# A change to a kernel

A Trainium2 kernel in raw Bass. Each change is traced through the code before it is run; then its result is given, and at the end why.

## The inputs

From the reference program:

~~~python
D_MODEL = 2048
BATCH = 1
SEQ = 256
DEPTH = 1
CTX_LEN = 256
GRID_W = 64
HEAD_DIM = 128
ATT_W = (3 * D_MODEL) // 4
N_Q_HEADS = ATT_W // HEAD_DIM
N_KV_HEADS = 4
Q_PER_KV = N_Q_HEADS // N_KV_HEADS
KV_W = N_KV_HEADS * HEAD_DIM
FNET_W = D_MODEL // 4
N_FNET_GROUPS = 4
FNET_GROUP = FNET_W // N_FNET_GROUPS
ROPE_THETA = 10000.0
ROPE_AXIS_DIM = HEAD_DIM // 2
ROPE_NFREQ = ROPE_AXIS_DIM // 2
Q_BLOCK = 128
EPS = 1e-6
OFF_Q = 0
OFF_K = OFF_Q + ATT_W
OFF_V = OFF_K + KV_W
OFF_ZA = OFF_V + KV_W
OFF_UB = OFF_ZA + ATT_W
OFF_ZB = OFF_UB + FNET_W
OFF_GA = OFF_ZB + FNET_W
OFF_GB = OFF_GA + D_MODEL
IN_W = OFF_GB + D_MODEL
R_ZA = 0
R_UB = OFF_UB - OFF_ZA
R_ZB = OFF_ZB - OFF_ZA
R_GA = OFF_GA - OFF_ZA
R_GB = OFF_GB - OFF_ZA
DEPTH_2 = 2
N_MIXERS = 2
N_SSD_LAYERS = (DEPTH_2 + 1) // 2
N_DSA_LAYERS = DEPTH_2 // 2
DN_ALPHA = (2.0 * DEPTH_2) ** 0.25
DN_BETA = (8.0 * DEPTH_2) ** -0.25
LN_EPS = 1e-5
RMS_EPS = 1e-6
SSD_EXPAND = 2
SSD_D_INNER = SSD_EXPAND * D_MODEL
def setup_inputs(seed=0):
    out = dict(first_inputs(seed))
    for name, value in second_inputs(seed + 1).items():
        if name != "x":
            out[name + "_2"] = value
    return out
def setup_inputs(seed=0):
    import zlib
    import numpy as np
    out = dict(_drawn_inputs(seed))
    spreads = {}
    factors = {'ctx': 3.193,
     'b_ada': 7.295,
     'norm_g': 8.0,
     'q_norm_g': 8.0,
     'k_norm_g': 8.0,
     'final_g': 4.876,
     'ssd_conv_b_2': 5.303,
     'ssd_d_skip_2': 25.742,
     'ssd_norm_g_2': 7.802,
     'dsa_q_norm_g_2': 8.0,
     'dsa_kv_norm_g_2': 8.0}
    for name, (base, spread) in spreads.items():
        noise = np.random.default_rng([zlib.crc32(name.encode()), seed]).standard_normal(out[name].shape)
        drawn = base * np.exp(spread * noise) if base else spread * noise
        out[name] = __import__('jax').numpy.asarray(drawn.astype(out[name].dtype))
    for name, factor in factors.items():
        out[name] = (out[name] * factor).astype(out[name].dtype)
    return out
~~~

## The kernel

This version passes the check below. Parts that the changes do not touch are left out, as marked.

~~~python
from contextlib import ExitStack
import numpy as np
import concourse.bass as bass
from concourse import mybir
F32 = mybir.dt.float32
F32R = mybir.dt.float32r
ALU = mybir.AluOpType
ACT = mybir.ActivationFunctionType
AX_X = mybir.AxisListType.X
ds = bass.ds
P = 128
L = 256
TT = L // P
D = 2048
KD = D // P
CB = 512
# ... lines 17 to 20 left out
ATT_SCALE = DH ** -0.5
COL_Q, COL_K, COL_V, COL_ZA, COL_UB, COL_ZB, COL_GA, COL_GB = 0, 1536, 2048, 2560, 4096, 4608, 5120, 7168
G, R, HD, NS = 8, 8, 64, 128
SSD_IN = 10304
ALPHA = 4.0 ** 0.25
# ... lines 26 to 30 left out
T_ID = 0
T_TRI = T_ID + 128
# ... lines 33 to 39 left out
T_W = T_DFTC + 256
T_TX = T_ROPE
# ... lines 42 to 49 left out
V_W = 374
RAW = 4
SPLIT = 4
HI2 = 4096
# ... lines 54 to 59 stand in the diff
    t[:, T_ID:T_ID + 128] = np.eye(P)
    tri = (i[:, None] <= i[None, :]).astype(np.float32)
    t[:, T_TRI:T_TRI + 384] = np.concatenate([tri, np.ones((P, P)), tri], 1)
    t[:, T_NEG:T_NEG + 128] = np.where(i[None, :] > i[:, None], NEG, 0.0)
# ... lines 64 to 72 left out
        for tt in range(TT):
# ... lines 74 to 90 left out
def tile_list():
    tiles = []
    def blocks(seg, n, per, dmas=1, width=CB):
        for b in range(n):
            for j in range(per):
                tiles.append((seg, b, j, dmas, width))
    blocks("ada", 8, 4)
    blocks("in", 10, 4)
    blocks("gate_a", 4, 4)
    blocks("gate_b", 4, 8)
    blocks("proj", 4, 4)
# ... lines 102 to 109 stand in the diff
    blocks("idx_q", 2, 1)
    blocks("lat_gate", 6, 4)
    for b in range(8):
        tiles.append(("head_q", b, 0, 1, CB))
        tiles.append(("head_kv", b, 0, 4, CB))
    blocks("lat_out", 4, 8)
    return tiles
def build(nc, a, out, acs_dram):
    TILES = tile_list()
    NU = 2 * len(TILES)
    FIRST = {}
# ... lines 121 to 124 left out
    def linear(f, n, step, i):
        if isinstance(i, int):
            return f(n + step * i)
        return f(n) + i * (f(n + step) - f(n))
    def width(unit):
# ... lines 130 to 136 stand in the diff
                    seg == "in" and b in (1, 5, 6, 7, 8, 9))
                BLOCKS.append((seg, "act" if scalar else "dve"))
# ... lines 139 to 144 stand in the diff
        n = BI[seg]
        if isinstance(b, int):
            return freed_count(BLOCKS[n + b][1], n + b)
        return freed_count(BLOCKS[n][1], n) + b
    def ready(seg, b=0):
        per = 2 * (1 + max(t[2] for t in TILES if t[0] == seg))
        return 2 * FIRST[seg] + per + per * b
    with ExitStack() as ctx:
# ... lines 153 to 158 left out
        raw = nc.alloc_sbuf_tensor_at("raw", [P, RAW, 4, CB], F32, offset=at)
# ... lines 160 to 165 left out
        actf = nc.alloc_sbuf_tensor_at("actf", [P, 2 * KD * L], F32, offset=at)
        at += 2 * KD * L * 4
        gated = nc.alloc_sbuf_tensor_at("gated", [P, 2, 32, L], F32R, offset=at)
        gatedf = nc.alloc_sbuf_tensor_at("gatedf", [P, 2 * 32 * L], F32, offset=at)
# ... lines 170 to 173 left out
        side = nc.alloc_sbuf_tensor_at("side", [P, 4096], F32, offset=at)
        at += 4096 * 4
        tables = nc.alloc_sbuf_tensor_at("tables", [P, T_W], F32, offset=at)
# ... lines 177 to 181 left out
        t1 = nc.alloc_sbuf_tensor_at("t1", [P, 256], F32, offset=at)
# ... lines 183 to 185 left out
        sm = nc.alloc_sbuf_tensor_at("sm", [P, 96], F32, offset=at)
        at += 96 * 4
        arena = ctx.enter_context(nc.sbuf_tensor("arena", [P, (at - nc.sbuf_base) // 4], F32))
        ident = tables[:, T_ID:T_ID + 128]
        tx = tables[:, T_TX:T_TX + 1792]
        ps = ctx.enter_context(nc.psum_tensor("ps", [P, 8, 512], F32))
        raw_landed = [sem(f"raw_landed{s}") for s in range(RAW)]
        hi_done = sem("hi_done")
        lo_done = sem("lo_done")
        units_used = sem("units_used")
        act_freed = sem("act_freed")
        dve_freed = sem("dve_freed")
        def tile_source(seg, b, j):
            def rows(w, k0, c0, n=CB, chunks=4):
                return w[k0:k0 + chunks * P, :].rearrange("(c p) n -> p c n", p=P)[:, :, ds(c0, n)]
            k0 = j * 512
# ... lines 202 to 217 left out
            if seg == "out":
                return [(0, 4, rows(a["w_out"], k0, b * CB))]
            if seg == "ssd_x":
                return [(0, 4, rows(a["ssd_w_in_2"], k0, b * CB + 4096))]
            if seg == "ssd_bc":
# ... lines 223 to 228 stand in the diff
                return [(0, 4, rows(a["dsa_w_in_2"], k0, 512, 336))]
            if seg == "idx_q":
                return [(0, 4, rows(a["dsa_w_idx_q_2"], 0, b * CB))]
            if seg == "lat_gate0":
# ... lines 233 to 244 left out
        def each(engine, turns, body):
            body(0)
            if turns > 1:
                with engine.Fori(1, turns) as i:
                    body(i)
# ... lines 250 to 271 left out
        S = {n: sem(n) for n in names}
        block = ctx.enter_context(nc.Block())
        @block.sync
        def _(sp):
            def load(n, b, i=0, step=0):
                seg, _, j, _, w = TILES[n]
                if n >= RAW or not isinstance(i, int):
                    sp.wait_ge(lo_done, 2 * (n - RAW) + 2 + 2 * step * i)
                for c0, c, src in tile_source(seg, b, j):
                    sp.dma_start(raw[:, n % RAW, c0:c0 + c, :w], src).then_inc(raw_landed[n % RAW], 16)
            def segment(seg, per, nblocks):
                n0 = FIRST[seg]
                def two(i):
                    for k in range(2):
                        for j in range(per):
                            load(n0 + k * per + j, 2 * i + k, i, 2 * per)
                each(sp, nblocks // 2, two)
            segment("ada", 4, 8)
            for n in range(FIRST["in"], FIRST["gate_a"]):
                load(n, TILES[n][1])
            segment("gate_a", 4, 4)
            segment("gate_b", 8, 4)
            segment("proj", 4, 4)
# ... lines 295 to 309 stand in the diff
            def heads(i):
                for k in range(2):
                    for j in range(2):
                        load(FIRST["head_q"] + 2 * k + j, 2 * i + k, i, 4)
# ... lines 314 to 316 left out
        def _(e):
            def split(u, i=0, step=0):
                t, h = u // 2, u % 2
                w = width(u)
                if h == 0:
                    e.wait_ge(raw_landed[t % RAW], linear(landed, t, step // 2, i))
                if u >= SPLIT:
                    e.wait_ge(units_used, linear(lambda v: v - SPLIT + 1, u, step, i))
                e.activation(w_hi[:, u % SPLIT, :, :w], raw[:, t % RAW, 2 * h:2 * h + 2, :w],
                             ACT.Copy).then_inc(hi_done, 1)
            def splits(u0, n, i=0, step=0):
                for u in range(u0, u0 + n):
                    if u < NU:
                        split(u, i, step)
            def fixed():
                e.wait_ge(S["small_loaded"], 16 * 13)
            def segment(seg, per, nblocks, epilogue):
                u0 = 2 * FIRST[seg]
                def two(i):
                    for k in range(2):
                        splits(u0 + (k * per * 2) + 4, 2 * per, i, 4 * per)
                        epilogue(2 * i + k, k)
                last_apart(e, seg, nblocks // 2, two)
# ... lines 340 to 408 left out
            for b in range(6):
# ... lines 410 to 412 left out
                if b in (0, 2, 3, 4):
                    for tt in range(4 if b == 0 else 2):
                        bank = tt if b == 0 else (0 if b % 2 == 0 else 2) + tt
# ... lines 416 to 437 left out
            def kv_turn(kv):
                def ahead(m):
                    if isinstance(kv, int):
                        split(u0 + 48 + 8 * kv + m)
                    else:
                        split(u0 + 48 + m, kv, 8)
                def exps(j):
                    e.wait_ge(S["max_ready"], 3 * kv + j + 1)
                    e.wait_ge(S["probs_turned"], 3 * kv + j)
                    for tt in range(2):
                        e.activation(probs[:, tt * 512:(tt + 1) * 512], ps[:, 4 + tt, :], ACT.Exp,
                                     bias=sm[:, 58 + tt:59 + tt], scale=ATT_SCALE,
# ... lines 450 to 453 left out
                def high(j):
# ... lines 455 to 532 left out
            def conv_silu(dst, nb, b):
                for n in range(2):
# ... lines 535 to 539 left out
                    e.activation(dst[:, n * 512:(n + 1) * 512], tx[:, n * 512:(n + 1) * 512],
                                 ACT.Silu).then_inc(S["conv_silu"], 1)
            def x_tokens(b, k):
                e.wait_ge(S["xt_turned"], b + 1)
                fixed()
                e.activation(gatedf[:, ds(1024 * b, 1024)].rearrange("p (b c) -> p b c", b=2),
                             ps[:, 4 + 2 * k:6 + 2 * k, :], ACT.Copy).then_inc(S["xt_copied"], 1)
# ... lines 547 to 556 left out
            def conv_bc(i):
                for k in range(2):
# ... lines 559 to 564 left out
                    conv_silu(side[:, ds(b * 1024, 1024)], 8, b)
            each(e, 2, conv_bc)
            def dt_splits(u0):
# ... lines 568 to 574 stand in the diff
                e.activation(tx[0:64, 512:768], tx[0:64, 256:512], ACT.Exp, scale=-1.0).then_inc(S["dt_act"], 1)
                splits(u0 + 1, 1)
# ... lines 577 to 604 stand in the diff
                    e.wait_ge(S["acs_staged"], g + 1)
                    e.wait_ge(S["y_mm"], g)
                for h in range(4 * n, 4 * n + 4):
                    for tt in range(2):
                        o = h * 384 + tt * 256
                        w = 256 - tt * 128
                        ins = e.activation(ex[:, o:o + w], rb[:, h * 256 + tt * 128:h * 256 + 256], ACT.Relu,
                                           scale=-1.0, bias=sm[:, 76 + tt * 8 + h:77 + tt * 8 + h])
                ins.then_inc(S["diff_ready"], 1)
# ... lines 614 to 654 stand in the diff
                e.wait_ge(rstd, 1)
                for q in range(4):
                    for n in range(2):
                        piece = x[:, n, q * 512:(q + 1) * 512]
                        e.activation(piece, piece, ACT.Identity, scale=sm[:, 44 + n:45 + n],
                                     bias=sm[:, 46 + n:47 + n]).then_inc(act_sem, 1)
# ... lines 661 to 664 left out
            e.wait_ge(units_used, ready("lat_q"))
            for n in range(2):
                e.activation(tx[:, n * 512:(n + 1) * 512], ps[:, n, :], ACT.Copy).then_inc(act_freed if n == 1 else S["half_read"], 1)
            splits(u0 + 12, 8)
            e.wait_ge(units_used, ready("lat_kv"))
            for n in range(2):
                e.activation(tx[:, 1024 + n * 336:1360 + n * 336], ps[:, 2 + n, 0:336], ACT.Copy).then_inc(act_freed if n == 1 else S["half_read"], 1)
            e.wait_ge(act_freed, freed("lat_kv"))
            lats = [tx[:, 0:512], tx[:, 512:1024], tx[:, 1024:1280], tx[:, 1360:1616]]
            for n, v in enumerate(lats):
                if n:
                    e.wait_ge(S["lat_sq"], n)
                e.activation(t0[:, 0:512 if n < 2 else 256], v, ACT.Square, accum_out=sm[:, 32 + n:33 + n]).then_inc(S["lat_sq"], 1)
            def gate_silu(seg, first):
                def go(b, k):
                    e.wait_ge(units_used, ready(seg, b))
# ... lines 681 to 715 left out
            def heads_turn(t, k, ahead, i, softmax=True, project=True):
# ... lines 717 to 730 left out
                def high(h):
# ... lines 732 to 775 left out
        def _(e):
            def split(u, i=0, step=0):
                t, h = u // 2, u % 2
                w = width(u)
                e.wait_ge(hi_done, linear(lambda v: v + 1, u, step, i))
                e.tensor_tensor(w_lo[:, u % SPLIT, :, :w], raw[:, t % RAW, 2 * h:2 * h + 2, :w],
                                w_hi[:, u % SPLIT, :, :w].bitcast(F32), ALU.subtract).then_inc(lo_done, 1)
            def splits(u0, n, i=0, step=0):
                for u in range(u0, u0 + n):
                    if u < NU:
                        split(u, i, step)
            def segment(seg, per, nblocks, epilogue):
                u0 = 2 * FIRST[seg]
                def two(i):
                    for k in range(2):
                        splits(u0 + (k * per * 2) + 4, 2 * per, i, 4 * per)
                        epilogue(2 * i + k, k)
                last_apart(e, seg, nblocks // 2, two)
# ... lines 794 to 909 left out
                def ahead(m):
                    if isinstance(kv, int):
                        split(u0 + 48 + 8 * kv + m)
                    else:
                        split(u0 + 48 + m, kv, 8)
# ... lines 915 to 1055 left out
            def dt_splits(u0):
                def step(ins):
                    ins.then_inc(S["dt_step"], 1)
                e.wait_ge(S["dt_act"], 1)
                step(e.scalar_tensor_tensor(out=mag, in0=y, scalar=-1.0, in1=y, op0=ALU.mult, op1=ALU.max))
                splits(u0, 1)
                e.wait_ge(S["dt_act"], 3)
# ... lines 1063 to 1071 left out
                e.wait_ge(S["dt_act"], 4)
# ... lines 1073 to 1077 left out
                splits(u0 + 3, 1)
                e.wait_ge(S["dt_step"], 8)
                step(e.tensor_scalar(adt, dt, sm[0:64, 66:67], -1.0, ALU.mult, ALU.mult))
                e.wait_ge(S["dt_step"], 9)
# ... lines 1082 to 1176 stand in the diff
                    for tt in range(2):
                        v = x[:, tt, ds(512 * b, 512)]
                        e.scalar_tensor_tensor(out=v, in0=v, scalar=ALPHA, in1=ps[:, 2 * k + tt, :], op0=ALU.mult,
                                               op1=ALU.add).then_inc(dve_freed if tt else S[name], 1)
                return go
            def layer_norm(dve, stats, act_sem, rstd, rows):
# ... lines 1183 to 1186 left out
                e.tensor_scalar(sm[:, 38:40], sm[:, 33:37:2], LN_EPS, None, ALU.add).then_inc(stats, 1)
# ... lines 1188 to 1192 left out
                e.wait_ge(rows, 32)
                for q in range(4):
# ... lines 1195 to 1198 left out
                    for n in range(2):
                        e.wait_ge(dve, 11 + 4 * q + n + 1)
                        v = x[:, n, q * 512:(q + 1) * 512]
                        e.tensor_tensor(v, v, side[:, D + q * 512:D + (q + 1) * 512], ALU.add).then_inc(dve, 1)
# ... lines 1203 to 1219 left out
            for c in range(6):
                bank, o = (4 + c // 2, (c % 2) * 256) if c < 4 else (6, (c - 4) * 256)
# ... lines 1222 to 1232 left out
            bias = side[:, 3456:3840]
# ... lines 1234 to 1338 left out
            add = residual("lat_out", "half_read")
# ... lines 1340 to 1345 left out
        def _(e):
            def fixed():
                e.wait_ge(S["small_loaded"], 16 * 13)
            def bc(dst, src, done):
                e.dma_start(dst, src.partition_broadcast(P)).then_inc(done, 16)
# ... lines 1351 to 1362 left out
            e.wait_ge(act_freed, freed("in", 1))
# ... lines 1364 to 1367 left out
            bc(side[:, D:2 * D], a["final_g"], S["final_loaded"])
            e.wait_ge(dve_freed, freed("out", 3))
            e.wait_ge(S["out_step"], 8)
            bc(t0[:, 384:448], a["ssd_d_skip_2"], S["rows_loaded"])
# ... lines 1372 to 1388 stand in the diff
                              t1[:, 0:128].rearrange("p (t h) -> p t h", t=2)[:, :, ds(8 * g, 8)]).then_inc(S["acs_staged"], 1)
                e.wait_ge(S["cb_ready"], g)
                fixed()
                e.tensor_copy(tx[:, 1024:1280], side[:, ds(256 * g, 256)]).then_inc(S["b_staged"], 1)
                e.wait_ge(S["y_lo"], 4 * g)
                fixed()
                e.tensor_copy(sm[:, 72:76], vec[:, ds(4 * g + V_SSDG, 4)]).then_inc(S["g_staged"], 1)
            each(e, G, stage_scan)
            e.wait_ge(S["cb_ready"], G)
# ... lines 1398 to 1400 left out
            e.wait_ge(units_used, 2 * FIRST["lat_out"])
# ... lines 1402 to 1409 left out
        def _(e):
            def unit(u, i, step, body):
                e.wait_ge(lo_done, linear(lambda v: v + 1, u, step, i))
                for c in range(2):
                    last = body(c, u % SPLIT)
                last.then_inc(units_used, 1)
            def tokens_out(banks, left, kc, slot, c, first, last, w=CB):
                for bank, (hi, lo) in zip(banks, left):
                    e.matmul(ps[:, bank, :w], hi, w_hi[:, slot, c, :w], start=first, stop=False)
                    e.matmul(ps[:, bank, :w], hi, w_lo[:, slot, c, :w], start=False, stop=False)
                    ins = e.matmul(ps[:, bank, :w], lo, w_hi[:, slot, c, :w], start=False, stop=last)
                return ins
# ... lines 1422 to 1430 left out
            def tok(src, kc, tt):
                return src[:, 0, kc, tt * P:(tt + 1) * P], src[:, 1, kc, tt * P:(tt + 1) * P]
            def gemm(u0, n, src, bank, by_token, i=0, step=0, w=CB, kc0=0, starts=True, ends=True, after=None):
                for m in range(n):
                    def body(c, slot, m=m):
                        kc = kc0 + 2 * m + c
                        if after is not None and kc % 4 == 0:
                            e.wait_ge(after, kc // 4 + 1)
                        first, last = starts and m == 0 and c == 0, ends and m == n - 1 and c == 1
                        if by_token:
                            return tokens_out((bank, bank + 1), (tok(src, kc, 0), tok(src, kc, 1)), kc, slot, c, first, last, w)
                        return features_out(bank, src[:, 0, kc, :], src[:, 1, kc, :], slot, c, first, last)
                    unit(u0 + m, i, step, body)
            def pair_free(n, i=0):
                for sem_, who in ((act_freed, "act"), (dve_freed, "dve")):
                    if n >= 2 and isinstance(i, int) and freed_count(who, n + 2 * i - 2):
                        e.wait_ge(sem_, freed_count(who, n + 2 * i - 2))
            def segment(seg, per, nblocks, body):
                n0 = BI[seg]
                who = BLOCKS[n0][1]
# ... lines 1451 to 1476 left out
            def modulation(b, k, i, u0, step, cols=cols, bank=0, m0=0, n=8):
                for m in range(m0, m0 + n):
                    def body(c, slot, m=m):
                        kc = 2 * m + c
                        e.matmul(ps[:, bank + 2 * k, :], cols[:, kc, :], w_hi[:, slot, c, :], start=kc == 0, stop=False)
                        return e.matmul(ps[:, bank + 2 * k, :], cols[:, kc, :], w_lo[:, slot, c, :], start=False, stop=kc == 15)
# ... lines 1483 to 1523 left out
                        def body(c, slot, m=m, b=b):
                            kc = 2 * m + c
                            return tokens_out([4 * b + t for t in range(4)],
                                              [tok(act, kc, 0), tok(act, kc, 1), tok(gated, kc, 0), tok(gated, kc, 1)],
                                              kc, slot, c, kc == 0, kc == 15)
# ... lines 1529 to 1643 left out
            e.wait_ge(act_freed, freed("gate_b", 3))
# ... lines 1645 to 1649 left out
            e.wait_ge(dve_freed, freed("proj", 3))
# ... lines 1651 to 1659 left out
                    if q >= 2:
                        e.wait_ge(low_done, q - 1)
                    turn4(lambda c, tt: x[:, tt, c * P:(c + 1) * P], q, 4 + 2 * (q % 2)).then_inc(done, 1)
# ... lines 1663 to 1679 stand in the diff
                e.wait_ge(S["xt_copied"], b)
                for fc in range(4):
                    for tt in range(2):
# ... lines 1683 to 1692 left out
            def bc_block(b, k, i, u0, step):
# ... lines 1694 to 1696 left out
                gemm(u0 + 4, 4, act, 2 * k, False, i, step, kc0=8, starts=False)
            segment("ssd_x", 4, 8, x_block)
            segment("ssd_bc", 4, 4, bc_block)
# ... lines 1700 to 1765 stand in the diff
            gemm(u0, 8, act, 0, True, after=S["x3_lo"])
            pair_free(BI["lat_kv"])
            gemm(u0 + 8, 8, act, 2, True, w=336)
# ... lines 1769 to 1789 left out
            e.wait_ge(act_freed, freed("idx_q", 1))
            for h in range(16):
# ... lines 1792 to 1795 left out
                bank = 4 + h % 4
# ... lines 1797 to 1901 left out
    acs = nc.dram_tensor("acs_dram", (64, L), F32, kind="Internal").ap()
# ... lines 1903 to 1905 left out
~~~

## The check

Each version is built for the chip and then run in the instruction-level simulator with its race detector on. The run must end, and the outputs must be finite and agree with the reference within bounds. A version can fail by a data race, a semaphore race, a deadlock, NaN or inf, wrong values, a read of memory that it has not written, or a refusal by the build. The simulator fills memory that was never written with NaN and refuses most reads of bytes that still belong to an earlier tile. The race detector takes semaphore waits and drains, with what follows from them, as order. Queue order serves between TensorE's matmuls and transposes, except in the row-tile case below; on another engine it does not order a compute instruction's write after an earlier compute instruction's read, whatever the distance. It also counts as data races, when nothing orders them, two engines on one PSUM bank and 32-partition quadrant, reads included; two matmuls from different row tiles of one tiling mode into one bank and quadrant; and two Pool instructions in which different Q7 cores both read or both write the same 16 partitions, the cores being counted from each operand's start partition. A wait on an engine's compute instruction covers its earlier compute instructions. Most reads of SBUF or PSUM bytes last written under another tensor's name are refused, padding included.

## Change 1, to the kernel above

~~~diff
--- before.py
+++ after.py
@@ -54,6 +54,10 @@
 LO = 8192
 LO2 = 12288
 SPARE = 14336
+ZS = LO
+EX = LO + 2048
+RB = LO + 5120
+YL = 28
 def make_tables():
     t = np.zeros((P, T_W), np.float32)
     i = np.arange(P)
@@ -102,8 +106,9 @@
     blocks("out", 4, 4)
     blocks("ssd_x", 8, 4)
     blocks("ssd_bc", 4, 4)
-    blocks("ssd_z", 8, 4)
-    blocks("ssd_out", 32, 1)
+    blocks("ssd_z", 2, 4)
+    blocks("ssd_zo", 6, 8)
+    blocks("ssd_out", 8, 1)
     blocks("lat_q", 1, 4)
     blocks("lat_kv", 1, 4, 1, 336)
     blocks("lat_gate0", 2, 4)
@@ -130,7 +135,11 @@
         return TILES[unit // 2][4]
     BLOCKS = []
     for seg, _, _, _, _ in TILES:
-        if seg not in ("head_q", "head_kv") and all(seg != s for s, _ in BLOCKS):
+        if seg == "ssd_zo" and all(seg != s for s, _ in BLOCKS):
+            for _ in range(6):
+                BLOCKS.append((seg, "act"))
+                BLOCKS.extend([(seg, "dve")] * 4)
+        elif seg not in ("head_q", "head_kv") and all(seg != s for s, _ in BLOCKS):
             nb = 1 + max(t[1] for t in TILES if t[0] == seg)
             for b in range(nb):
                 scalar = seg in ("gate_a", "gate_b", "ssd_z", "lat_q", "lat_kv", "lat_gate0", "idx_q", "lat_gate") or (
@@ -139,6 +148,12 @@
     BI = {}
     for n, (seg, _) in enumerate(BLOCKS):
         BI.setdefault(seg, n)
+    Z_FREED = sum(1 for seg, who in BLOCKS[:BI["ssd_z"]] if who == "act")
+    OUT_FREED = sum(1 for seg, who in BLOCKS[:BI["ssd_z"]] if who == "dve")
+    def z_freed(b):
+        return Z_FREED + 1 + b
+    def out_freed(n):
+        return OUT_FREED + 1 + n
     def freed_count(engine, n):
         return sum(1 for _, who in BLOCKS[:n + 1] if who == engine)
     def freed(seg, b=0):
@@ -223,6 +238,8 @@
                 return [(0, 4, rows(a["ssd_w_in_2"], k0, b * CB + 8192))]
             if seg == "ssd_z":
                 return [(0, 4, rows(a["ssd_w_in_2"], k0, b * CB))]
+            if seg == "ssd_zo" and j < 4:
+                return [(0, 4, rows(a["ssd_w_in_2"], k0, b * CB + 2 * CB))]
             if seg == "lat_q":
                 return [(0, 4, rows(a["dsa_w_in_2"], k0, 0))]
             if seg == "lat_kv":
@@ -295,15 +312,21 @@
             segment("out", 4, 4)
             segment("ssd_x", 4, 8)
             segment("ssd_bc", 4, 4)
-            segment("ssd_z", 4, 8)
-            def out_group(g):
+            segment("ssd_z", 4, 2)
+            def out_tile(n, g, t, i, step):
                 w = a["ssd_w_out_2"].rearrange("(g c p) n -> p g c n", p=P, c=4)
+                sp.wait_ge(lo_done, 2 * (n - RAW) + 2 + 2 * step * i)
+                sp.dma_start(raw[:, n % RAW:n % RAW + 1, :, :],
+                             w[:, ds(g, 1), :, t * CB:(t + 1) * CB]).then_inc(raw_landed[n % RAW], 16)
+            def scan_loads(i):
+                n0 = FIRST["ssd_zo"]
+                for j in range(4):
+                    load(n0 + j, i, i, 8)
                 for t in range(4):
-                    n = FIRST["ssd_out"] + t
-                    sp.wait_ge(lo_done, 2 * (n - RAW) + 2 + 8 * g)
-                    sp.dma_start(raw[:, n % RAW:n % RAW + 1, :, :],
-                                 w[:, ds(g, 1), :, t * CB:(t + 1) * CB]).then_inc(raw_landed[n % RAW], 16)
-            each(sp, G, out_group)
+                    out_tile(n0 + 4 + t, i, t, i, 8)
+            each(sp, 6, scan_loads)
+            for t in range(8):
+                out_tile(FIRST["ssd_out"] + t, 6 + t // 4, t % 4, 0, 0)
             for n in range(FIRST["lat_q"], FIRST["lat_gate"]):
                 load(n, TILES[n][1])
             segment("lat_gate", 4, 6)
@@ -568,7 +591,7 @@
                 e.wait_ge(S["rows_loaded"], 16 * 5)
                 e.wait_ge(S["conv_silu"], 24)
                 e.wait_ge(S["dt_mm"], 1)
-                e.activation(tx[0:64, 0:256], ps[0:64, 4, 0:256], ACT.Identity, bias=sm[0:64, 65:66]).then_inc(S["dt_act"], 1)
+                e.activation(tx[0:64, 0:256], ps[0:64, 6, 0:256], ACT.Identity, bias=sm[0:64, 65:66]).then_inc(S["dt_act"], 1)
                 e.activation(sm[0:64, 66:67], sm[0:64, 64:65], ACT.Exp).then_inc(S["dt_act"], 1)
                 splits(u0, 1)
                 e.wait_ge(S["dt_step"], 1)
@@ -577,28 +600,16 @@
                 e.wait_ge(S["dt_step"], 2)
                 e.activation(tx[0:64, 1024:1280], tx[0:64, 768:1024], ACT.Ln).then_inc(S["dt_act"], 1)
                 splits(u0 + 2, 6)
-            def z_two(i):
-                for k in range(2):
-                    ahead = 2 * FIRST["ssd_z"] + 8 * k + 4
-                    if k == 0 and isinstance(i, int):
-                        dt_splits(ahead)
-                    elif isinstance(i, int):
-                        splits(ahead, 4)
-                        e.activation(x[:, :, :], x[:, :, :], ACT.Copy, scale=ALPHA).then_inc(S["x_scaled"], 1)
-                        splits(ahead + 4, 4)
-                    else:
-                        splits(ahead, 8, i, 16)
-                    b = 2 * i + k
-                    e.wait_ge(units_used, ready("ssd_z", b))
-                    for n in range(2):
-                        fixed()
-                        e.activation(gatedf[:, ds(b * 1024 + LO + n * 512, 512)], ps[:, 2 * k + n, :],
-                                     ACT.Silu).then_inc(act_freed if n == 1 else S["half_read"], 1)
-            each(e, 4, z_two)
-            ex = actf[:, 1024:4096]
-            rb = actf[:, 5120:7168]
+            Z0 = 2 * FIRST["ssd_z"]
+            ZO = 2 * FIRST["ssd_zo"]
             U0 = 2 * FIRST["ssd_out"]
-            e.wait_ge(units_used, ready("ssd_z", 7))
+            ex = gatedf[:, EX:EX + 3072]
+            rb = gatedf[:, RB:RB + 2048]
+            def z_silu(k, used):
+                e.wait_ge(units_used, used)
+                for n in range(2):
+                    e.activation(gatedf[:, ZS + k * 1024 + n * 512:ZS + k * 1024 + (n + 1) * 512], ps[:, 4 + n, :],
+                                 ACT.Silu).then_inc(act_freed if n == 1 else S["half_read"], 1)
             def decay(g, n):
                 if n == 0:
                     e.wait_ge(S["r_loaded"], 16 * g + 16)
@@ -614,41 +625,72 @@
                 e.wait_ge(S["diff_ready"], 2 * g + n + 1)
                 part = ex[:, n * 1536:(n + 1) * 1536]
                 e.activation(part, part, ACT.Exp, scale=-1.0).then_inc(S["decay_ready"], 1)
-            def scan_turn(g):
-                def ahead(m):
-                    if not isinstance(g, int) or g > 0:
-                        split(U0 - 8 + m, g, 8)
-                decay(g, 1)
-                for m in range(4, 8):
-                    ahead(m)
+            def y_squares(g):
                 e.wait_ge(S["y_step"], 4 * g + 2)
                 for n in range(2):
                     if n == 1:
                         e.wait_ge(S["y_act"], 3 * g + 1)
-                    e.activation(ps[:, 7, :], tx[:, n * 512:(n + 1) * 512], ACT.Square,
+                    e.activation(ps[:, 6 + n, :], tx[:, n * 512:(n + 1) * 512], ACT.Square,
                                  accum_out=sm[:, 32 + n:33 + n]).then_inc(S["y_act"], 1)
-                ahead(8)
+            def y_root(g):
                 e.wait_ge(S["y_step"], 4 * g + 3)
                 e.activation(sm[:, 40:42], sm[:, 36:38], ACT.Sqrt).then_inc(S["y_act"], 1)
+            def y_scale(g):
                 e.wait_ge(S["y_step"], 4 * g + 4)
                 for n in range(2):
                     part = tx[:, n * 512:(n + 1) * 512]
                     e.activation(part, part, ACT.Copy, scale=sm[:, 44 + n:45 + n]).then_inc(S["y_ready"], 1)
-                ahead(9)
+            def y_high(g, o=0):
                 e.wait_ge(S["g_staged"], g + 1)
                 for c in range(4):
                     if c % 2 == 0:
                         e.wait_ge(S["y_turned"], 2 * g + 1 + c // 2)
-                    e.activation(act[:, 0, c, :], ps[:, 5 + c // 2, (c % 2) * 256:(c % 2) * 256 + 256], ACT.Copy,
+                    e.activation(gated[:, 0, o + c, :], ps[:, 6 + c // 2, (c % 2) * 256:(c % 2) * 256 + 256], ACT.Copy,
                                  scale=sm[:, 72 + c:73 + c]).then_inc(S["y_hi"], 1)
-                ahead(10)
-                ahead(11)
-                if not isinstance(g, int) or g < G - 1:
-                    decay(g + 1, 0)
+            dt_splits(Z0 + 4)
+            z_silu(0, ready("ssd_z", 0))
+            splits(Z0 + 12, 4)
             decay(0, 0)
-            each(e, G - 1, scan_turn)
-            scan_turn(G - 1)
-            splits(U0 + 60, 8)
+            e.activation(x[:, :, :], x[:, :, :], ACT.Copy, scale=ALPHA).then_inc(S["x_scaled"], 1)
+            splits(Z0 + 16, 2)
+            decay(0, 1)
+            splits(Z0 + 18, 2)
+            z_silu(1, ready("ssd_z", 1))
+            y_squares(0)
+            y_root(0)
+            y_scale(0)
+            decay(1, 0)
+            decay(1, 1)
+            def scan_turn(g, k, i):
+                def ahead(m, n=1):
+                    splits(ZO + 16 * k + m, n, i, 32)
+                ahead(4, 4)
+                y_high(g - 1)
+                ahead(8, 4)
+                z_silu(k, ZO + 16 * k + 8 + 32 * i)
+                y_squares(g)
+                ahead(12)
+                y_root(g)
+                ahead(13)
+                y_scale(g)
+                ahead(14)
+                decay(g + 1, 0)
+                ahead(15)
+                ahead(16)
+                decay(g + 1, 1)
+                ahead(17, 3)
+            def scan_two(i):
+                scan_turn(2 * i + 1, 0, i)
+                scan_turn(2 * i + 2, 1, i)
+            each(e, 3, scan_two)
+            y_high(6)
+            splits(U0 + 4, 2)
+            y_squares(7)
+            y_root(7)
+            y_scale(7)
+            splits(U0 + 6, 4)
+            y_high(7, 4)
+            splits(U0 + 10, 10)
             def layer_norm(stats, act_sem, rstd):
                 e.wait_ge(stats, 1)
                 e.activation(sm[:, 40:42], sm[:, 38:40], ACT.Sqrt).then_inc(act_sem, 1)
@@ -1082,95 +1124,124 @@
                 step(e.tensor_tensor_scan(acs, dd, adt, 0.0, ALU.mult, ALU.add))
                 splits(u0 + 4, 4)
                 e.wait_ge(S["dt_turned"], 1)
-                e.tensor_copy(t1[:, :], ps[:, 5, 0:256]).then_inc(S["dt_ready"], 1)
-            def z_two(i):
-                for k in range(2):
-                    ahead = 2 * FIRST["ssd_z"] + 8 * k + 4
-                    if k == 0 and isinstance(i, int):
-                        dt_splits(ahead)
-                    else:
-                        splits(ahead, 8, i, 16)
-            each(e, 4, z_two)
-            e.wait_ge(act_freed, freed("ssd_z", 7))
-            e.wait_ge(units_used, ready("ssd_z", 7))
-            e.wait_ge(S["xt_copied"], 8)
-            e.wait_ge(S["x_scaled"], 1)
-            e.wait_ge(S["acs_stored"], 16)
-            ex = actf[:, 1024:4096]
-            xdt = actf[:, 7168:8192]
+                e.tensor_copy(t1[:, :], ps[:, 7, 0:256]).then_inc(S["dt_ready"], 1)
+            Z0 = 2 * FIRST["ssd_z"]
+            ZO = 2 * FIRST["ssd_zo"]
+            U0 = 2 * FIRST["ssd_out"]
+            ex = gatedf[:, EX:EX + 3072]
             cbm = t0[:, 0:384]
-            U0 = 2 * FIRST["ssd_out"]
-            def add_out(t, g):
-                n = 4 * g - 4 + t
-                e.wait_ge(units_used, ready("ssd_out", n))
-                e.wait_ge(dve_freed, freed("ssd_out", n - 4))
-                v = x[:, :, t * 512:(t + 1) * 512]
-                e.tensor_tensor(v, ps[:, 2 * (t % 2):2 * (t % 2) + 2, :], v, ALU.add).then_inc(dve_freed, 1)
-            def scan_turn(g):
-                def ahead(m):
-                    if not isinstance(g, int):
-                        split(U0 - 8 + m, g, 8)
-                def add(t):
-                    if not isinstance(g, int):
-                        add_out(t, g)
-                def masked(n):
-                    e.wait_ge(S["decay_ready"], 2 * g + n + 1)
-                    v = ex[:, n * 1536:(n + 1) * 1536].rearrange("p (h l) -> p h l", h=4)
-                    e.tensor_tensor(v, v, cbm.unsqueeze(1).to_broadcast([P, 4, 384]), ALU.mult).then_inc(S["m_ready"], 1)
+            yb = tx[:, 0:1024]
+            def masked(g, n):
+                if n == 0:
+                    e.wait_ge(S["cb_ready"], g + 1)
+                    e.wait_ge(S["m_ready"], 2 * g)
+                    e.tensor_tensor(cbm, ps[:, 0, 0:384], tables[:, T_TRI:T_TRI + 384], ALU.mult).then_inc(S["cb_masked"], 1)
+                    e.wait_ge(S["cb_masked"], g + 1)
+                e.wait_ge(S["decay_ready"], 2 * g + n + 1)
+                v = ex[:, n * 1536:(n + 1) * 1536].rearrange("p (h l) -> p h l", h=4)
+                e.tensor_tensor(v, v, cbm.unsqueeze(1).to_broadcast([P, 4, 384]), ALU.mult).then_inc(S["m_ready"], 1)
+            def weighted(g):
                 v = gatedf[:, ds(1024 * g, 1024)].rearrange("p (t h d) -> p t h d", t=2, d=HD)
-                yb = tx[:, 0:1024]
                 dt = t1[:, 128:256].rearrange("p (t h) -> p t h", t=2)
-                e.wait_ge(S["y_mm"], g)
-                e.tensor_tensor(xdt.rearrange("p (t h d) -> p t h d", t=2, d=HD), v,
-                                dt[:, :, ds(8 * g, 8)].unsqueeze(3).to_broadcast([P, 2, R, HD]),
-                                ALU.mult).then_inc(S["xdt_step"], 1)
-                e.wait_ge(S["cb_ready"], g + 1)
-                e.wait_ge(S["m_ready"], 2 * g)
-                e.tensor_tensor(cbm, ps[:, 4, 0:384], tables[:, T_TRI:T_TRI + 384], ALU.mult).then_inc(S["cb_masked"], 1)
-                e.wait_ge(S["cb_masked"], g + 1)
-                masked(0)
-                masked(1)
-                ahead(4)
-                ahead(5)
                 e.wait_ge(S["y_turned"], 2 * g)
                 e.tensor_tensor(yb.rearrange("p (t h d) -> p t h d", t=2, d=HD), v,
                                 t0[:, ds(8 * g + 384, 8)].unsqueeze(1).unsqueeze(3).to_broadcast([P, 2, R, HD]),
                                 ALU.mult).then_inc(S["xdt_step"], 1)
-                add(0)
-                ahead(6)
-                ahead(7)
-                add(1)
+                e.wait_ge(S["xdt_step"], 2 * g + 1)
+                e.tensor_tensor(v, v, dt[:, :, ds(8 * g, 8)].unsqueeze(3).to_broadcast([P, 2, R, HD]),
+                                ALU.mult).then_inc(S["xdt_step"], 1)
+            def y_gated(g, k):
                 e.wait_ge(S["y_mm"], g + 1)
-                e.wait_ge(S["xdt_step"], 2 * g + 2)
-                e.tensor_tensor(yb.rearrange("p (b c) -> p b c", b=2), ps[:, 5:7, :], yb.rearrange("p (b c) -> p b c", b=2),
+                e.tensor_tensor(yb.rearrange("p (b c) -> p b c", b=2), ps[:, 6:8, :], yb.rearrange("p (b c) -> p b c", b=2),
                                 ALU.add).then_inc(S["y_step"], 1)
                 e.wait_ge(S["y_step"], 4 * g + 1)
-                e.tensor_tensor(yb, yb, gatedf[:, ds(1024 * g + LO, 1024)], ALU.mult).then_inc(S["y_step"], 1)
-                ahead(8)
+                e.wait_ge(act_freed, z_freed(g))
+                e.tensor_tensor(yb, yb, gatedf[:, ZS + k * 1024:ZS + (k + 1) * 1024], ALU.mult).then_inc(S["y_step"], 1)
+            def y_mean(g):
                 e.wait_ge(S["y_act"], 3 * g + 2)
                 e.tensor_scalar(sm[:, 36:38], sm[:, 32:34], 1.0 / 512, EPS, ALU.mult, ALU.add).then_inc(S["y_step"], 1)
+            def y_rstd(g):
                 e.wait_ge(S["y_act"], 3 * g + 3)
                 e.reciprocal(sm[:, 44:46], sm[:, 40:42]).then_inc(S["y_step"], 1)
-                ahead(9)
-                add(2)
+            def y_low(g, oh=0, o=YL):
                 for c in range(4):
                     if c % 2 == 0:
                         e.wait_ge(S["y_hi"], 4 * g + 2 + c)
-                    e.scalar_tensor_tensor(out=act[:, 1, c, :], in0=ps[:, 5 + c // 2, (c % 2) * 256:(c % 2) * 256 + 256],
-                                           scalar=sm[:, 72 + c:73 + c], in1=act[:, 0, c, :].bitcast(F32),
+                    e.scalar_tensor_tensor(out=gated[:, 1, o + c, :],
+                                           in0=ps[:, 6 + c // 2, (c % 2) * 256:(c % 2) * 256 + 256],
+                                           scalar=sm[:, 72 + c:73 + c], in1=gated[:, 0, oh + c, :].bitcast(F32),
                                            op0=ALU.mult, op1=ALU.subtract).then_inc(S["y_lo"], 1)
-                ahead(10)
-                ahead(11)
+            dt_splits(Z0 + 4)
+            splits(Z0 + 12, 8)
+            e.wait_ge(S["xt_copied"], 8)
+            e.wait_ge(S["acs_stored"], 16)
+            masked(0, 0)
+            masked(0, 1)
+            weighted(0)
+            y_gated(0, 0)
+            y_mean(0)
+            y_rstd(0)
+            e.wait_ge(S["x_scaled"], 1)
+            def scan_turn(g, k, i):
+                def ahead(m, n=1):
+                    splits(ZO + 16 * k + m, n, i, 32)
+                def add(t):
+                    e.wait_ge(units_used, ZO + 16 * k + 10 + 2 * t + 32 * i)
+                    e.wait_ge(dve_freed, out_freed(4 * g - 8 + t))
+                    v = x[:, :, t * 512:(t + 1) * 512]
+                    e.tensor_tensor(v, ps[:, 2 * (t % 2):2 * (t % 2) + 2, :], v, ALU.add).then_inc(dve_freed, 1)
+                masked(g, 0)
+                masked(g, 1)
+                ahead(4, 4)
+                weighted(g)
+                y_low(g - 1)
+                ahead(8, 4)
+                y_gated(g, (k + 1) % 2)
+                ahead(12)
+                y_mean(g)
+                ahead(13)
+                add(0)
+                y_rstd(g)
+                ahead(14, 2)
+                add(1)
+                ahead(16, 2)
+                add(2)
+                ahead(18, 2)
                 add(3)
-            each(e, G, scan_turn)
+            def scan_two(i):
+                scan_turn(2 * i + 1, 0, i)
+                scan_turn(2 * i + 2, 1, i)
+            each(e, 3, scan_two)
+            def add_last(n):
+                t = n % 4
+                e.wait_ge(units_used, U0 + 2 * (n - 24) + 2)
+                e.wait_ge(dve_freed, out_freed(n - 4))
+                v = x[:, :, t * 512:(t + 1) * 512]
+                e.tensor_tensor(v, ps[:, 2 * (t % 2):2 * (t % 2) + 2, :], v, ALU.add).then_inc(dve_freed, 1)
+            masked(7, 0)
+            masked(7, 1)
+            weighted(7)
+            y_low(6)
+            splits(U0 + 4, 2)
+            y_gated(7, 1)
+            y_mean(7)
+            add_last(24)
+            y_rstd(7)
+            splits(U0 + 6, 2)
+            add_last(25)
+            splits(U0 + 8, 2)
+            add_last(26)
+            y_low(7, 4, 0)
+            splits(U0 + 10, 2)
+            add_last(27)
             def piece_stats(q, seg, b, dve):
-                e.wait_ge(dve_freed, freed(seg, b))
+                e.wait_ge(dve_freed, freed(seg, b) if seg != "ssd_out" else out_freed(24 + b))
                 for n in range(2):
                     e.bn_stats(t0[:, n * 24 + q * 6:n * 24 + q * 6 + 6], x[:, n, q * 512:(q + 1) * 512]).then_inc(dve, 1)
             for t in range(4):
-                splits(U0 + 60 + 2 * t, 2)
-                add_out(t, G)
-                piece_stats(t, "ssd_out", 28 + t, S["ln_dve"])
+                splits(U0 + 12 + 2 * t, 2)
+                add_last(28 + t)
+                piece_stats(t, "ssd_out", 4 + t, S["ln_dve"])
             def residual(seg, name):
                 def go(b, k):
                     e.wait_ge(units_used, ready(seg, b))
@@ -1372,17 +1443,17 @@
             e.dma_start(sm[0:64, 64:65], a["ssd_a_log_2"].rearrange("(h o) -> h o", o=1)).then_inc(S["rows_loaded"], 16)
             e.dma_start(sm[0:64, 65:66], a["ssd_dt_bias_2"].rearrange("(h o) -> h o", o=1)).then_inc(S["rows_loaded"], 16)
             for n in range(2):
-                e.dma_start(gatedf[:, LO + 4096 + n * 512:LO + 4608 + n * 512].rearrange("p (c h) -> p c h", c=8),
+                e.dma_start(gatedf[:, LO + YL * 256 + n * 512:LO + YL * 256 + (n + 1) * 512].rearrange("p (c h) -> p c h", c=8),
                             a["ssd_w_in_2"][n * 1024:(n + 1) * 1024, 10240:10304].rearrange("(c p) h -> p c h", p=P)
                             ).then_inc(S["rows_loaded"], 16)
             e.wait_ge(S["dt_step"], 10)
             e.dma_start(acs_dram, tx[0:64, 256:512]).then_inc(S["acs_stored"], 16)
             e.wait_ge(S["acs_stored"], 16)
-            e.wait_ge(units_used, ready("ssd_z", 7))
-            e.wait_ge(S["conv_silu"], 24)
+            e.wait_ge(S["dt_ready"], 1)
+            e.wait_ge(S["xt_copied"], 8)
             def stage_scan(g):
                 e.wait_ge(S["diff_ready"], 2 * g)
-                e.dma_start(actf[:, 5120:7168], acs_dram[ds(8 * g, 8), :].rearrange("h l -> (h l)").partition_broadcast(P)
+                e.dma_start(gatedf[:, RB:RB + 2048], acs_dram[ds(8 * g, 8), :].rearrange("h l -> (h l)").partition_broadcast(P)
                             ).then_inc(S["r_loaded"], 16)
                 fixed()
                 e.tensor_copy(sm[:, 76:92].rearrange("p (t h) -> p t h", t=2),
@@ -1663,17 +1734,17 @@
             e.wait_ge(S["gate_ready"], 1)
             turn_x(S["normed2"], 2, 2, S["x2_lo"], S["x2_turned"])
             def dt_product():
-                w = gatedf[:, LO + 4096:LO + 5120]
+                w = gatedf[:, LO + YL * 256:LO + YL * 256 + 1024]
                 for kc in range(KD):
                     for v in range(2):
-                        ins = e.matmul(ps[0:64, 4, 0:256], w[:, kc * 64:(kc + 1) * 64], act[:, v, kc, :].bitcast(F32),
+                        ins = e.matmul(ps[0:64, 6, 0:256], w[:, kc * 64:(kc + 1) * 64], act[:, v, kc, :].bitcast(F32),
                                        start=kc == 0 and v == 0, stop=kc == KD - 1 and v == 1)
                 ins.then_inc(S["dt_mm"], 1)
             def turn_dt():
                 e.wait_ge(S["dt_step"], 10)
                 for n in range(4):
                     o = (256, 384, 1536, 1664)[n]
-                    ins = e.transpose(ps[:, 5, n * 64:(n + 1) * 64], tx[0:64, o:o + P], ident[0:64, 0:64])
+                    ins = e.transpose(ps[:, 7, n * 64:(n + 1) * 64], tx[0:64, o:o + P], ident[0:64, 0:64])
                 ins.then_inc(S["dt_turned"], 1)
             def turn_group(b, k):
                 e.wait_ge(S["conv_silu"], 2 * b + 2)
@@ -1700,66 +1771,85 @@
             e.wait_ge(S["rows_loaded"], 16 * 5)
             e.wait_ge(S["xt_copied"], 8)
             dt_product()
-            def z_block(b, k, i, u0, step):
-                gemm(u0, 8, act, 2 * k, True, i, step)
-                if k == 0 and isinstance(i, int):
-                    turn_dt()
-            segment("ssd_z", 4, 8, z_block)
-            ex = actf[:, 1024:4096]
+            Z0 = 2 * FIRST["ssd_z"]
+            ZO = 2 * FIRST["ssd_zo"]
+            U0 = 2 * FIRST["ssd_out"]
+            ex = gatedf[:, EX:EX + 3072]
             bst = tx[:, 1024:1280]
-            xdt = actf[:, 7168:8192]
-            U0 = 2 * FIRST["ssd_out"]
-            e.wait_ge(act_freed, freed("ssd_z", 7))
-            def out_tile(t, g):
-                n = 4 * g - 4 + t
-                e.wait_ge(dve_freed, freed("ssd_out", n - 2))
-                bank = 2 * (t % 2)
-                for m in range(2):
-                    def body(c, slot, m=m):
-                        kc = 2 * m + c
-                        return tokens_out((bank, bank + 1), (tok(act, kc, 0), tok(act, kc, 1)), kc, slot, c, kc == 0, kc == 3)
-                    if t == 0:
-                        e.wait_ge(S["y_lo"], 4 * g - 2 + 2 * m)
-                    if isinstance(g, int):
-                        unit(U0 - 8 + 8 * g + 2 * t + m, 0, 0, body)
-                    else:
-                        unit(U0 - 8 + 2 * t + m, g, 8, body)
-            def scan_turn(g):
-                later = not isinstance(g, int)
+            def group_products(g):
                 e.wait_ge(S["b_staged"], g + 1)
                 e.wait_ge(S["cb_masked"], g)
-                e.matmul(ps[:, 4, 0:256], bst[:, 0:P], side[:, ds(256 * g + 2048, 256)], start=True, stop=True)
-                e.matmul(ps[:, 4, 256:384], bst[:, P:2 * P], side[:, ds(256 * g + 2048 + P, P)],
+                e.matmul(ps[:, 0, 0:256], bst[:, 0:P], side[:, ds(256 * g + 2048, 256)], start=True, stop=True)
+                e.matmul(ps[:, 0, 256:384], bst[:, P:2 * P], side[:, ds(256 * g + 2048 + P, P)],
                          start=True, stop=True).then_inc(S["cb_ready"], 1)
-                if later:
-                    out_tile(0, g)
-                    out_tile(1, g)
-                e.wait_ge(S["xdt_step"], 2 * g + 1)
+            def y_product(g):
+                e.wait_ge(S["xdt_step"], 2 * g + 2)
                 e.wait_ge(S["y_lo"], 4 * g)
+                xdt = gatedf[:, ds(1024 * g, 1024)]
                 for n in range(2):
                     e.wait_ge(S["m_ready"], 2 * g + n + 1)
                     for h in range(4 * n, 4 * n + 4):
                         cs = slice(h * HD, (h + 1) * HD)
                         m = ex[:, h * 384:(h + 1) * 384]
-                        e.matmul(ps[:, 5, cs], m[:, 0:128], xdt[:, h * HD:(h + 1) * HD], start=True, stop=True)
-                        e.matmul(ps[:, 6, cs], m[:, 128:256], xdt[:, h * HD:(h + 1) * HD], start=True, stop=False)
-                        ins = e.matmul(ps[:, 6, cs], m[:, 256:384], xdt[:, 512 + h * HD:512 + (h + 1) * HD],
-                                       start=False, stop=True)
+                        x0, x1 = xdt[:, h * HD:(h + 1) * HD], xdt[:, 512 + h * HD:512 + (h + 1) * HD]
+                        e.matmul(ps[:, 6, cs], m[:, 0:128], x0, start=True, stop=True)
+                        e.matmul(ps[:, 7, cs], m[:, 128:256], x0, start=True, stop=False)
+                        ins = e.matmul(ps[:, 7, cs], m[:, 256:384], x1, start=False, stop=True)
                 ins.then_inc(S["y_mm"], 1)
-                if later:
-                    out_tile(2, g)
-                    out_tile(3, g)
+            def y_turn(g):
                 e.wait_ge(S["y_ready"], 2 * g + 2)
                 for c in range(4):
                     for tt in range(2):
                         o = tt * 512 + c * P
-                        ins = e.transpose(ps[:, 5 + c // 2, (c % 2) * 256 + tt * P:(c % 2) * 256 + (tt + 1) * P],
+                        ins = e.transpose(ps[:, 6 + c // 2, (c % 2) * 256 + tt * P:(c % 2) * 256 + (tt + 1) * P],
                                           tx[:, o:o + P], ident)
                     if c % 2 == 1:
                         ins.then_inc(S["y_turned"], 1)
-            each(e, G, scan_turn)
+            def out_tile(t, g, u0, i, step, high=0, low=YL):
+                n = 4 * g + t
+                e.wait_ge(dve_freed, out_freed(n - 2))
+                bank = 2 * (t % 2)
+                for m in range(2):
+                    def body(c, slot, m=m):
+                        kc = 2 * m + c
+                        left = [(gated[:, 0, high + kc, tt * P:(tt + 1) * P],
+                                 gated[:, 1, low + kc, tt * P:(tt + 1) * P]) for tt in range(2)]
+                        return tokens_out((bank, bank + 1), left, kc, slot, c, kc == 0, kc == 3)
+                    if t == 0:
+                        e.wait_ge(S["y_lo"], 4 * g + 2 + 2 * m)
+                    unit(u0 + 2 * t + m, i, step, body)
+            pair_free(BI["ssd_z"])
+            gemm(Z0, 8, act, 4, True)
+            turn_dt()
+            group_products(0)
+            e.wait_ge(act_freed, z_freed(0))
+            gemm(Z0 + 8, 8, act, 4, True)
+            y_product(0)
+            def scan_turn(g, k, i):
+                u0 = ZO + 16 * k
+                e.wait_ge(dve_freed, out_freed(4 * g - 6))
+                group_products(g)
+                e.wait_ge(act_freed, z_freed(g))
+                gemm(u0, 4, act, 4, True, i, 32, ends=False)
+                y_turn(g - 1)
+                gemm(u0 + 4, 4, act, 4, True, i, 32, kc0=8, starts=False)
+                y_product(g)
+                for t in range(4):
+                    out_tile(t, g - 1, u0 + 8, i, 32)
+            def scan_two(i):
+                scan_turn(2 * i + 1, 0, i)
+                scan_turn(2 * i + 2, 1, i)
+            each(e, 3, scan_two)
+            e.wait_ge(dve_freed, out_freed(22))
+            group_products(7)
+            y_turn(6)
+            y_product(7)
+            for t in range(3):
+                out_tile(t, 6, U0, 0, 0)
+            y_turn(7)
+            out_tile(3, 6, U0, 0, 0)
             for t in range(4):
-                out_tile(t, G)
+                out_tile(t, 7, U0 + 8, 0, 0, 4, 0)
             turn_x(S["ln_dve"], 15, 4, S["x3_lo"], S["x3_turned"])
             u0 = 2 * FIRST["lat_q"]
             pair_free(BI["lat_q"])
~~~

### Trace

1. Hunks in order.
   - Constants place ZS, EX, RB and YL in gated's low plane.
   - The tile list becomes ssd_z 2x4, ssd_zo 6x8, ssd_out 8.
   - BLOCKS adds six times (act, four dve), with `z_freed` and `out_freed`.
   - `tile_source` gains ssd_zo, and SP loads z and out tiles alternately.
   - ACT: dt moves to bank 6, z_silu to banks 4,5, and the scan is pipelined by one group.
   - DVE: dt turn in bank 7, in-place xdt, y in banks 6,7, adds one group late.
   - Pool: dt weights at YL, r rows at RB, new waits.
   - PE: cb in bank 0, z in 4,5, y in 6,7, out tiles in 0..3.

2. Space in gatedf (16384 floats). ZS is 8192..10240, EX 10240..13312, RB 13312..15360, YL 8192+7168=15360..16384. They are disjoint and end exactly at the end. The x groups fill 0..8192. No new allocation.

3. Tile and unit numbers. ZO=Z0+16 and U0=ZO+96. SP trip i loads z columns `b * CB + 2 * CB`, group i+2 (2 to 7), then out rows of group i. Turn g=i+1 needs z of g+1 and out of g-1, which matches. The wait `2 * (n - RAW) + 2 + 2 * step * i` gives +16 per trip, eight tiles. The last eight tiles use groups 6 and 7 with step 0. Counts agree.

4. Splits. ACT: Z0+4..11, 12..15, 16,17, 18,19, so up to ZO+3. Each turn covers offsets 4..19: 4+4+1+1+1+1+1+3=16. DVE: 4+4+1+1+2+2+2=16. Tail ACT: 2+4+10 reaches U0+19. Tail DVE: 2+2+2+2+8 reaches U0+19. The old end was 64+3 and the new one is 16+3, so the following segment starts alike.

5. Free counts. Act blocks: 2+6=8, as before. Dve: 24+8=32, as before. `add(t)` adds n=4g-4+t and waits out_freed(4g-8+t), which is n-4. `add_last(24)` waits U0+2 and `add_last(28)` U0+10; both match units. `piece_stats` with b=4+t waits out_freed(28+t).

6. Does bank 0 collide between cb and out tiles? Before `group_products(g)` PE waits out_freed(4g-6), the t=2 tile of group g-2, the last bank-0 reader. For g=1 this is OUT_FREED-1, already met. At g=0, `pair_free(BI["ssd_z"])` covers the bc block in banks 0,1. Out tile 0 then waits y_lo 4g-2, incremented by DVE after `masked(g, 0)` read bank 0. Out tile 1 of group 0 waits out_freed(-1)=OUT_FREED, covering the last bc block in 2,3. Closed.

7. Banks 4,5. Each z gemm waits z_freed of the previous group, incremented after the second half is read. The first gemm follows xt_copied 8. The final `turn_x` uses 4..7 after ln_dve, and DVE passed z_freed(7) in `y_gated(7, 1)`. Interleaved y_turn writes 6,7 only, so the open accumulation in 4,5 keeps its bits; the Trainium skill's PSUM page confines a first_mm clear to its own bank.

8. Banks 6,7. dt_product follows xt_copied 8. y_product(0) follows ACT's dt read through z_freed(0), and DVE's bank 7 copy through m_ready. Then: y_mm, DVE add, y_step 4g+2, ACT Square into 6+n, y_ready, transposes, y_turned by bank, y_hi pairs, y_lo. y_product(g) waits y_lo 4g. Every pair of engines on a bank has a wait between; ACT reads 6 while PE writes 7, which are different banks.

9. Is x overwritten too early? y_high(0) writes floats 0..1024, xdt of group 0, after y_turned 1, hence after y_product(0). For g>=1 xdt starts at 1024. y_high(7,4) takes 1024..2048, group 1, long used. y_high(g-1) over the previous high parts: ACT's split of offset 19 waited for all 16 units of the former turn. y_low follows through y_hi. y_low(7,4,0) takes 8192..9216, z slot 0, last read by y_gated(6); y_step 26, ACT, y_act and DVE's later wait order it. out_tile(3,6) still reads [0,0..3] and [1,28..31], both untouched.

10. z slots. Group 0 slot 0, group 1 slot 1. Turn g=1,k=0 fills slot 0 with group 2 and reads slot 1. Turn 6,k=1 fills slot 1 with group 7 and reads slot 0. The reader two groups back is covered by `y_squares`' wait for y_step. Good.

11. Names. ex, rb, xdt and z are written and read under gatedf; y halves under gated, PE included. The dt weights are written and read as gatedf at one offset. No crossed read appears.

12. In-place weighting: yb reads v, then `xdt_step >= 2g+1` precedes the write of v, and PE waits 2g+2. yb's overwrite waits y_turned 2g. For g=0 acs_stored and dt_turned protect tx[256:512]. t1's write reaches `weighted` through dt_ready, Pool, b_staged and cb_ready.

13. Removed Pool waits: conv_silu 24 is inside ACT's dt_splits, then dt_act, DVE, dt_ready. The units_used wait protected act, now only read here. RB's previous PE reads ended before the kept `freed("out", 3)`.

14. Startup deadlock? DVE's `splits(Z0 + 12, 8)` ends at Z0+19, so needs PE's second z gemm finished. PE reaches it after group_products(0), which needs only b_staged 1 from Pool (dt_ready, already given) and z_freed(0). ACT's decay(0,*) needs only Pool. PE's y_product comes afterwards. decay(1,0) needs Pool stage 1, which needs diff_ready 2. No cycle.

15. Middle turn. PE does four units then y_turn(g-1); ACT split 7 needs four used. y_high then y_low release y_product(g). ACT's 12 needs unit 8, whose y_lo is met. DVE's 12 precedes y_mean and ACT's 12 precedes y_root: consistent. out_tile(2) waits add(0), out_tile(3) waits add(1), and ACT 17..19 follow. decay(g+1,0) needs Pool stage g+1, which needs y_lo 4g, already met.

16. Last turns. PE y_product(7) precedes units U0..; ACT's U0+4,5 precede y_squares(7). DVE add_last(24) needs U0+2, then y_rstd, ACT U0+6..9, PE y_turn(7), y_high(7,4), y_low, and group 7 tiles with y_lo 30 and 32. out_tile(0,7) waits out_freed(26), added before y_low. No cycle.

17. Operands: ACT writes fp32 to PSUM, Pool touches SBUF only, and matmul slices of a register-offset AP resemble the existing `side` operand. Register use cannot be counted from the printed lines.

18. No fault found. The riskiest access is cb sharing bank 0 with out tiles, closed by out_freed(4g-6) and y_lo 4g-2. The forecast is a pass.

Verdict before the run: it passes the check (chance of passing: 84 in 100).

### Result

The version passed the check. It also gave the right result on a Trainium2 chip.

## Why change 1 passed

A near version failed with a data race:

~~~text
PsumBankConflict: PSUM bank conflict (core 0): DVE READ(ps) and the earlier Activation READ(ps) both use PSUM bank 6, partitions 0-31, and nothing orders them: the earlier instruction is Activation instruction #695 and engine DVE is only synchronized with Activation instructions through #694.
Prior Instruction I-2566 : ACT Activation out=[dt.float32r@gated_54_set+256:[[16384, 128], [1, 256]]] in=[dt.float32@ps_set+3328:[[4096, 128], [1, 256]], 0, dt.float32@sm_64_set+73:[[96, 128], [1, 1]], 0] func=ActivationFunctionType.Copy  update:S[y_hi]++1
[cut]
~~~

From that version to this one:

~~~diff
--- before.py
+++ after.py
@@ -1166,5 +1166,6 @@
             def y_low(g, oh=0, o=YL):
                 for c in range(4):
-                    e.wait_ge(S["y_hi"], 4 * g + 1 + c)
+                    if c % 2 == 0:
+                        e.wait_ge(S["y_hi"], 4 * g + 2 + c)
                     e.scalar_tensor_tensor(out=gated[:, 1, o + c, :],
                                            in0=ps[:, 6 + c // 2, (c % 2) * 256:(c % 2) * 256 + 256],
~~~

Rule, from the check's text and the PSUM skill page: two engines may not be on one bank and quadrant unordered, reads included. The place most easily broken is the y turn, moved to banks 6 and 7. ACT's `y_high` copies `ps[:, 6 + c // 2, (c % 2) * 256:(c % 2) * 256 + 256]`, so c = 0 and 1 share bank 6 and c = 2 and 3 share bank 7. DVE's `y_low` reads the same halves.

The guard is `if c % 2 == 0:` with `e.wait_ge(S["y_hi"], 4 * g + 2 + c)`. For g = 0 DVE waits for 2 before bank 6 and for 4 before bank 7, so ACT has finished both halves of a bank before DVE reads either.

The near version waited `4 * g + 1 + c`, which is 1 at c = 0. Its message fits: the ACT read at ps+3328 is 6 × 512 + 256, its scale is sm+73 and its output is gated+256, all c = 1. DVE was synchronized only through #694, likely the c = 0 copy, while #695 could still be reading bank 6. The data dependency of each half was met; the bank rule was not. The DVE instruction is not printed; it is likely the c = 0 `scalar_tensor_tensor`. The paired wait also stood in the passing kernel, where these reads used banks 5 and 6.

The trace in hindsight. Step 8 decided the case: its chain "y_turned by bank, y_hi pairs, y_lo" holds the order that the near version lost, but it gives no y_hi values and does not say that two reads of one bank conflict. Step 18 instead named bank 0 as the riskiest access; its closing waits, `out_freed(4 * g - 6)` and y_lo 4g-2, recount correctly. The split totals of 16 per turn, the tail ends at U0+19 and the y_lo values 30 and 32 also hold. Step 17 rested on a resemblance to the `side` operand and left register use open; the build's acceptance settles both. Step 13's claim about earlier PE reads of RB leans on left-out lines, and the simulator run raised no race there. The chip's right result is a separate fact.

To carry over. When two engines read halves of one PSUM bank in turn, check that the second engine's semaphore value covers every access by the first to that bank, not only to the half being read.
